# A change to a kernel

A Trainium2 kernel in raw Bass. Each change is traced through the code before it is run; then its result is given, and at the end why.

## The inputs

From the reference program:

~~~python
D_MODEL = 1024
BATCH = 1
SEQ = 256
DEPTH = 1
PLE_DIM = 256
EPS = 1e-6
GLA_HEADS = 4
GLA_DK = D_MODEL // 2 // GLA_HEADS
GLA_DV = D_MODEL // GLA_HEADS
GLA_RANK = 16
GLA_TAU = 16.0
GLA_CHUNK = 64
GLA_QK_W = GLA_HEADS * GLA_DK
GLA_V_W = GLA_HEADS * GLA_DV
ATT_GROUPS = ((128, 1), (512, 4), (2048, 16))
ATT_HEADS_PER_GROUP = 4
ATT_HEAD_DIM = 128
N_ATT_GROUPS = len(ATT_GROUPS)
N_ATT_HEADS = N_ATT_GROUPS * ATT_HEADS_PER_GROUP
ATT_W = ATT_HEADS_PER_GROUP * ATT_HEAD_DIM
ATT_BLOCK = 128
REL_BUCKETS = 32
REL_MAX_DIST = 2048
D_FF = 4 * D_MODEL
NEG_INF = -1e30
SPLIT_SIZES = (GLA_QK_W, GLA_QK_W, GLA_V_W, GLA_V_W, GLA_RANK,
               N_ATT_GROUPS * 3 * ATT_W, 2 * D_MODEL)
IN_COLS = sum(SPLIT_SIZES)
DEPTH_2 = 2
CHUNK = 64
N_MIXERS = 2
N_CONV_LAYERS = (DEPTH_2 + 1) // 2
N_MLA_LAYERS = DEPTH_2 // 2
D_FF_2 = 2816
FFN_RES_WEIGHT = 0.5
CONV_WIDTH = 31
N_HEADS = 8
QK_NOPE = 128
QK_ROPE = 64
V_HEAD = 128
Q_LORA = 512
KV_LORA = 256
Q_BLOCK = 128
def setup_inputs(seed=0):
    out = dict(first_inputs(seed))
    for name, value in second_inputs(seed + 1).items():
        if name != "x":
            out[name + "_2"] = value
    return out
def setup_inputs(seed=0):
    import zlib
    import numpy as np
    out = dict(_drawn_inputs(seed))
    spreads = {}
    factors = {'ln1': 3.483,
     'b_a': 3.555,
     'gla_gn': 7.559,
     'ln2': 3.054,
     'ln3': 54.508,
     'ffn_norm1_2': 5.117,
     'mix_norm_2': 4.343,
     'ffn_norm2_2': 5.973,
     'conv_norm_2': 4.15,
     'mla_q_norm_2': 8.0,
     'mla_kv_norm_2': 8.0,
     'final_norm_2': 8.084}
    for name, (base, spread) in spreads.items():
        noise = np.random.default_rng([zlib.crc32(name.encode()), seed]).standard_normal(out[name].shape)
        drawn = base * np.exp(spread * noise) if base else spread * noise
        out[name] = __import__('jax').numpy.asarray(drawn.astype(out[name].dtype))
    for name, factor in factors.items():
        out[name] = (out[name] * factor).astype(out[name].dtype)
    return out
~~~

## The kernel

This version passes the check below. Parts that the changes do not touch are left out, as marked.

~~~python
from contextlib import ExitStack
import numpy as np
import concourse.bass as bass
from concourse import mybir
F32 = mybir.dt.float32
F32R = mybir.dt.float32r
BF16 = mybir.dt.bfloat16
I32 = mybir.dt.int32
ACT = mybir.ActivationFunctionType
ALU = mybir.AluOpType
AX_X = mybir.AxisListType.X
P = 128
D = 1024
T = 256
NT = T // P
NC = D // P
EPS = 1e-6
W = 256
RING = 8
ROUND_AHEAD = 5
REST_AHEAD = 4
PLE = 256
GLA_H, GLA_DK, GLA_DV, GLA_RANK, GLA_CHUNK = 4, 128, 256, 16, 64
GLA_QK, GLA_V = GLA_H * GLA_DK, GLA_H * GLA_DV
ATT_GROUPS = ((128, 1), (512, 4), (2048, 16))
ATT_G, ATT_H, HD = 3, 4, 128
ATT_W = ATT_H * HD
REL_BUCKETS, REL_MAX_DIST = 32, 2048
NEG = -1e30
FF1, FF2 = 4 * D, 2816
CONV_W = 31
MLA_H, NOPE, ROPE, VH, Q_LORA, KV_LORA = 8, 128, 64, 128, 512, 256
MLA_CHUNK = 64
ROPE_THETA = 10000.0
BIAS_N = 384
SHIFTED = T + CONV_W - 1
COL_HA = 2 * GLA_QK + 2 * GLA_V
COL_ATT = COL_HA + GLA_RANK
COL_GATE = COL_ATT + ATT_G * 3 * ATT_W
GAINS = (("ln1", 8), ("ln2", 8), ("ln3", 8), ("gla_gn", 8), ("ln_f", 8), ("ffn_norm1_2", 16),
# ... lines 41 to 46 left out
GAIN_N = _n
COPIES = [(h, q) for h in range(4) for q in range(4)]
COPIES_ACT, COPIES_DVE, COPIES_POOL = COPIES[0:5], COPIES[5:12], COPIES[12:16]
SILENT = ("conv", "ffn1_up0", )
ATT_AT = {2: (64, 68, 72), 0: (32, 36, 44), 1: (40, 48, 56)}
GLA_AT = {("gla_k", 0): "z", ("gla_k", 1): "log", ("gla_v", 0): "cum", ("gla_v", 1): "q'", ("gla_v", 2): "kdec",
          ("gla_v", 3): "scores", ("att_q2", 0): "upd0", ("att_q2", 1): "upd2", ("att_k2", 0): "o",
          ("att_k2", 1): "on0", ("att_v2", 0): "on1", ("att_v2", 1): "oT", ("att_q0", 0): "og0", ("att_q0", 1): "og1"}
WIDE = (["gla_q", "gla_k", "gla_v", "hr", "w_out", "mlp1", "mlp2", "pw2", "w_o"] + [f"att_{w}{g}" for w in "qkv" for g in range(3)]
        + [f"ffn{n}_{w}{i}" for n in (1, 2) for w in ("up", "down") for i in range(2)])
TOKENS = {("gla_q", 1): "w_in", ("uq_nope", 1): "ckv", ("ffn2_up1", 1): "ffn2_up1"}
TABLES_AT = [(0, 2), (0, 4), (0, 6), (1, 3), (1, 5)]
PLE_REST = [("w_pp1", 0, 0), ("w_pg2", 0, 0), ("w_pg3", 0, 0), ("ffn1_up0", 0, 0)]
# ... lines 60 to 73 left out
def rope_table():
    half = ROPE // 2
    freq = (ROPE_THETA ** (-2.0 * np.arange(half) / ROPE)).astype(np.float32)
    out = np.zeros((P, 1 + P), np.float32)
    for m in range(P):
        out[m, 0] = freq[m % half]
        if m % ROPE < half:
            out[m + half, 1 + m] = -1.0
        else:
            out[m - half, 1 + m] = 1.0
    return out
def lin(const, coeff, i):
    return const if i is None or coeff == 0 else i * coeff + const
class Phase:
    def __init__(self, name, src, groups, kns, moving, evac, layout="F", width=W, loop=None):
        self.name, self.src, self.groups, self.kns = name, src, groups, kns
        self.moving, self.evac, self.layout, self.width, self.loop = moving, evac, layout, width, loop
        self.k0 = [sum(kns[:j]) for j in range(len(kns))]
    def segments(self):
        if self.loop is None:
            yield list(range(self.groups)), None
            return
        first, per, turns = self.loop
        yield list(range(first)), None
        yield list(range(first, first + per)), turns
        yield list(range(first + per * turns, self.groups)), None
    def halves(self, g):
        return self.name in WIDE and (g < self.groups - 1 or self.evac[0] in ("keep", "keep_tok"))
    def block(self, g, j):
        return self.block0 + g * len(self.kns) + j
def program(nc, a, out):
    with ExitStack() as ctx:
        def sb(name, shape, dt=F32):
            return ctx.enter_context(nc.sbuf_tensor(name, shape, dt))
        def sem(name):
            return ctx.enter_context(nc.semaphore(name))
        guard = nc.sbuf_tensor("plain", [P, 64, T], F32)
        plain = guard.__enter__()
        guard.__exit__(None, None, None)
        parts = sb("parts", [P, 32, 2, T], F32R)
        raw_guard = nc.sbuf_tensor("raw", [P, RING, 4, 2, W], F32)
# ... lines 115 to 122 left out
        t1 = sb("t1", [P, 2, T])
# ... lines 124 to 137 left out
        tri = sb("tri", [P, P])
        flip = sb("flip", [P, P])
        gain = sb("gain", [P, GAIN_N])
        taps = sb("taps", [P, 2 * P])
        quad = sb("quad", [P, 32])
        ropec = sb("ropec", [P, 1 + P])
        cos = sb("cos", [P, T])
        sin = sb("sin", [P, T])
        consts = sb("consts", [P, 3])
        gain_both = sb("gain_both", [P, NC])
        gain_sq = sb("gain_sq", [P, NC])
        blast = sb("blast", [P, 16])
        mask = sb("mask", [1, 2, P], BF16)
        sbias = sb("sbias", [P, 2, ATT_G, T])
        logit = sb("logit", [P, 9 * P])
        probT = work[:, :, :].rearrange("p a b -> p (a b)")[:, 0:9 * P]
        wa2 = sbias[0:GLA_RANK + 1, 1, 0:2, :].rearrange("p a b -> p (a b)")
        ha = sbias[0:32, 1, 2, :]
        stat = sb("stat", [P, 24])
        idle = sb("idle", [1, 1])
        gain_rows = logit[0:GAIN_N, 0:P]
        dw_rows = sbias[:, 0, 0, :]
        relrow = t1[0:REL_BUCKETS + 1, 0, 0:ATT_G * ATT_H]
        onehot = probT[0:REL_BUCKETS + 1, :]
        posi = t1[:, 1, :].bitcast(I32)
        bias_dram = nc.dram_tensor("bias_rows", (ATT_G, ATT_H, BIAS_N), F32, kind="Internal").ap()
        ps = ctx.enter_context(nc.psum_tensor("ps", [P, 2, 2, 512], F32))
        misc = ctx.enter_context(nc.psum_tensor("misc", [P, 4, 512], F32))
        misc_flat = misc[:, :, :].rearrange("p a b -> p (a b)")
        def units(u, n=1):
            return plain[:, u:u + n, :] if u < 64 else extra[:, u - 64:u - 64 + n, :]
        def unit(u):
            return units(u)[:, 0, :]
        def flat(u, n=1):
            return plain[:, u:u + n, :].rearrange("p a b -> p (a b)")
        def bcast(ap, n):
            return ap.unsqueeze(1).to_broadcast([P, n, ap.shape[-1]])
        relout = flat(56, 5)[0:ATT_H, 0:ATT_G * BIAS_N]
        def rows(ap):
            return ap.rearrange("(k p) n -> p k n", p=P)
        def cols(ap, at=0, width=W):
            v = rows(ap)
            return lambda g, k, n: [(0, width, v[:, k:k + n, bass.ds(g * width + at, width)])]
        def pair_cols(a1, a2):
            v = rows(a1), rows(a2)
            return lambda g, k, n: [(0, W, v[g[1]][:, k:k + n, bass.ds(g[0] * W, W)])]
        def wide(ap, at, n):
            v = rows(ap)
            return lambda g, k, m: [(0, n, v[:, k:k + m, at:at + n])]
        def lora(ap, first, size, per_head, heads):
            v = ap.rearrange("(k p) h d -> p k h d", p=P)
            return lambda g, k, n: [(h * size, size, v[:, k:k + n, g * heads + h, first:first + size])
                                    for h in range(heads)]
# ... lines 191 to 194 left out
        def from_xa(k):
            return xa[:, k, :, :]
        def from_parts(c):
            return lambda k: parts[:, c + k, :, :]
        phases = []
        def add(*args, **kw):
            phases.append(Phase(*args, **kw))
# ... lines 202 to 228 left out
        def ffn(w, i, nxt):
            add(f"{w}_up{i}", pair_cols(a[f"{w}_w1_2"][i], a[f"{w}_w3_2"][i]), 2 * FF2 // W, K8,
                from_parts(22) if (w, i) == ("ffn1", 0) else from_xa, ("swiglu",), loop=(2, 4, 4))
            if nxt is None:
                add(f"{w}_down{i}", cols(a[f"{w}_w2_2"][i]), 4, K22, from_parts(0), ("out",), layout="T")
            else:
                add(f"{w}_down{i}", cols(a[f"{w}_w2_2"][i]), 4, K22, from_parts(0), ("resid", 0.5, nxt))
# ... lines 236 to 257 left out
        GATES = {"func": 1, "swiglu": 0.5, "glu": 0.5}
# ... lines 259 to 277 left out
        after = {"w_out": "mlp1", "mlp2": "w_pg", "pw2": "ffn2_up0", "ffn1_down0": "pw1", "ffn2_down0": "ffn1_up1",
                 "ffn1_down1": "mla_a", "w_o": "ffn2_up1"}
# ... lines 280 to 287 left out
        pair_of = {"w_out": "mlp1", "mlp2": "w_pg", **{f"w_pp{g}": "ln_f" for g in range(4)}, "ffn1_down0": "pw1", "pw2": "ffn2_up0",
                   "ffn2_down0": "ffn1_up1", "ffn1_down1": "mla_a", "w_o": "ffn2_up1"}
        norm_at = {"gla_q": "w_in", "mlp1": "mlp1", "w_pg0": "w_pg", "ffn1_up0": "ln_f", "pw1": "pw1",
                   "ffn2_up0": "ffn2_up0", "ffn1_up1": "ffn1_up1", "mla_a": "mla_a", "ffn2_up1": "ffn2_up1",
                   "ha": "w_in"}
        del norm_at["gla_q"]
        glu = units(8, 4).rearrange("p (s c) t -> p s c t", s=2)
        gains_turned = misc[:, 3, T + P:T + P + GAIN_N]
        conv_last = ps[:, 1 - by["pw1"].group0 % 2, 0, 0:T]
        def conv_out(i, c):
            return conv_last if (i, c) == (3, 1) else misc[:, i, c * T:(c + 1) * T]
        conv_ss = ps[:, by["pw1"].group0 % 2, 0, T:2 * T]
        def shifted(i):
            return flat(13 + 9 * (i % 2), 9)[:, 0:8 * SHIFTED].rearrange("p (c q t) -> p c q t", c=2, q=4)
        def shift_copy(i, h, q):
            at = CONV_W - 1 - h
            return shifted(i)[32 * h:32 * h + 32, :, q, at:at + T], glu[32 * q:32 * q + 32, i % 2, :, :]
        def conv_w(c):
            return flat(44 + 4 * c if c < 5 else 31 + 4 * (c - 5), 4).rearrange("p (m q n) -> p m q n", m=8, q=4)
        def conv_taps(c):
            tq = taps[:, c // 4 * P:(c // 4 + 1) * P].rearrange("p (m g) -> p m g", m=8)
            return tq[:, :, 4 * (c % 4):4 * (c % 4) + 4].unsqueeze(3).to_broadcast([P, 8, 4, 32])
        x_tok = flat(44, 8).rearrange("p (t n) -> p t n", t=NT)
        out_tok = flat(52, 8).rearrange("p (t n) -> p t n", t=NT)
        gain_row = flat(60, 4)
        def bias_of(h, t):
            b = sbias[:, h % 2, :, :]
            return bass.AP(b.tensor, b.offset + (t + 1) * P - 1, [list(b.ap[0]), [T, ATT_G], [-1, (t + 1) * P]])
        def softmax_places(ng, par):
            n, par = ng * P, par % 3
            at = par * 3 * P
            return (logit[:, at:at + n], logit[:, at + n:at + 3 * n], probT[:, at:at + n],
                    probT[:, at + n:at + 3 * n], stat[:, 8 * par:8 * par + 6])
        def logit_banks(ng, par):
            if ng == 1:
                return misc[:, par % 2, 0:P], misc[:, par % 2, P:3 * P]
            return misc[:, 0, 0:ng * P], misc_flat[:, 512:512 + 2 * ng * P]
        def probT_banks(ng, par):
            if ng == 1:
                return misc[:, 2 + par % 2, 0:P], misc[:, 2 + par % 2, P:3 * P]
            return logit_banks(ng, par)
# ... lines 329 to 354 left out
        ready = sem("ready")
        gate_in = sem("gate_in")
        gate_out = sem("gate_out")
        new_x = sem("new_x")
        squared = sem("squared")
        summed = sem("summed")
        norm_sum = sem("norm_sum")
        norm_root = sem("norm_root")
        norm_read = sem("norm_read")
        kept = sem("kept")
        const_ready = sem("const_ready")
        ple_high = sem("ple_high")
        ident_ready = sem("ident_ready")
        s_ln1 = sem("s_ln1")
        s_x2 = sem("s_x2")
        dve = sem("dve")
        actq = sem("actq")
        pool = sem("pool")
        s_pe = sem("s_pe")
        s_dv = sem("s_dv")
        s_ac = sem("s_ac")
        order = {"pe": {}, "dv": {}, "ac": {}}
        def name_steps(engine, names):
            for n in names:
                order[engine][n] = len(order[engine]) + 1
        def heads(*stages):
            return [f"mla{i - late}.{name}" for i in range(MLA_H + 4) for name, late in stages if 0 <= i - late < MLA_H]
        name_steps("pe", ["ln1T"] + [f"xT{c}" for c in range(4)]
                   + ["w_in.tokT", "gainT", "rel", "z", "cum", "scores", "koutT", "upd0", "upd1", "upd2", "o", "oT", "att0.qk0", "att0.qk"]
                   + [n for h in range(3) for n in (f"att{h}.pT", f"att{h}.pv", f"att{h + 1}.qk0", f"att{h + 1}.qk")]
                   + ["att3.pT", "att3.pv", "pT", "tapsT", "conv0", "conv1", "conv2", "conv3a", "conv3", "rope_k", "rope_q0", "rope_q1", "ckv.tokT"]
                   + heads(("qk", 0), ("pT", 2), ("pv", 3)) + ["ffn2_up1.tokT", "xtok0", "xtok1"])
        name_steps("dv", ["ln1", "gain", "rel", "z", "abs", "log", "b", "blast", "gla_in", "attn"]
                   + ["st0", "st1", "st2", "trig", "on0", "on1", "setup", "og"]
                   + [f"att{h}.{s}" for h in range(ATT_H) for s in ("max", "norm", "o")]
                   + ["ple_in", "lnf_gain", "taps", "lnf0", "lnf1", "lnf2", "lnf3", "glu0", "glu1", "glu2", "glu3"] + ["convn0a"] + [f"convn{i}" for i in range(4)]
                   + ["rope_k", "rope_q0", "rope_q1"]
                   + heads(("max", 0), ("norm", 1)) + ["outsum", "out"])
        name_steps("ac", ["log", "expb", "expd", "ktok", "o", "oroot", "trig"]
# ... lines 394 to 396 left out
        def pe_did(e, n):
            e.wait_ge(s_pe, order["pe"][n])
        def dv_did(e, n):
            e.wait_ge(s_dv, order["dv"][n])
        def ac_did(e, n):
            e.wait_ge(s_ac, order["ac"][n])
        def locate(s):
            return blocks[s]
# ... lines 405 to 446 left out
        def _(pe):
            mm = nc.tensor.matmul
            def product_group(p, g, i, per, first, part=None):
# ... lines 450 to 455 left out
                for j in range(len(p.kns)) if part is None else part:
# ... lines 457 to 459 left out
                    F = p.layout == "F"
                    def operands(kk, c):
                        mov, w = p.moving(p.k0[j] + kk), wsplit[:, slot, kk, :, :]
                        cut = slice(c * P, (c + 1) * P)
                        wh, wl = [w[:, h, cut] if F else w[:, h, :] for h in range(2)]
                        mh, ml = [mov[:, h, :] if F else mov[:, h, cut] for h in range(2)]
                        return mov, w, wh, wl, mh, ml
                    def high(kk, c, end):
                        mov, w, wh, _, mh, _ = operands(kk, c)
                        still, both = (wh, mov) if F else (mh, w)
                        return mm(ps[:, bank, c, :], still, both.rearrange("p h t -> p (h t)"),
                                  start=p.k0[j] + kk == 0, stop=end, skip_group_check=True)
                    def low(kk, c, end):
                        _, _, wh, wl, mh, ml = operands(kk, c)
                        still, moves = (wl, mh) if F else (ml, wh)
                        return mm(ps[:, bank, c, T:2 * T], still, moves, start=False, stop=end, skip_group_check=True)
# ... lines 476 to 478 left out
                    def input_there(kk, c):
                        if first and c == 0:
                            pe.wait_ge(ready, p.ready + p.k0[j] + kk + 1)
# ... lines 482 to 536 left out
            def norm_sum_step(name):
                q, n = pairs[name]
                pe.wait_ge(summed, q + n)
                if norms[name] >= 1:
                    pe.wait_ge(norm_root, norms[name])
                mm(misc[:, 3, 0:T], ones[:, :], acc[:, 0, :], start=True, stop=True,
                   skip_group_check=True).then_inc(norm_sum, 1)
            def transpose_to(dst, src, n=P):
                return nc.tensor.transpose(dst, src, ident[0:n, 0:n])
# ... lines 546 to 558 left out
            def input_sum(q):
                pe.wait_ge(squared, q + 1)
                for c in range(2):
                    last = mm(misc[:, 3, 0:T], ones[:, :], sq[:, q % 2, c, :], start=(q == 0 and c == 0),
                              stop=(q == 3 and c == 1), skip_group_check=True)
                last.then_inc(summed, 1)
                if q == 3:
                    pe.wait_ge(summed, 4)
                    pe.sem_inc(norm_sum, 1)
            def token_roots(name):
                pe.wait_ge(norm_root, norms[name] + 1)
                for t in range(NT):
                    last = transpose_to(misc[:, 3, T + t:T + t + 1], root[0:1, t * P:(t + 1) * P], 1)
                last.then_inc(s_pe, 1)
            def relative_bias():
                pe.wait_ge(s_setup, 16 * 6)
                for g in range(ATT_G):
                    last = mm(misc[0:ATT_H, g, 0:BIAS_N],
                              relrow[:, g * ATT_H:(g + 1) * ATT_H], onehot[:, g * BIAS_N:(g + 1) * BIAS_N],
                              start=True, stop=True)
                last.then_inc(s_pe, 1)
            def gla_step(k):
# ... lines 581 to 624 left out
                if k == "o":
# ... lines 626 to 631 left out
                    for t in range(NT):
                        for h in range(GLA_H):
                            at = t * D + h * GLA_DV
                            for n in range(max(1, 2 * t), 2 * t + 2):
                                r = (n % 2) * GLA_CHUNK
                                last = mm(misc_flat[r:r + GLA_CHUNK, at:at + GLA_DV],
                                          plain[:, h, n * GLA_CHUNK:(n + 1) * GLA_CHUNK],
                                          plain[:, 52 + (n - 1) * GLA_H + h, :],
                                          start=False, stop=True, skip_group_check=True)
                    last.then_inc(s_pe, 1)
                if k == "oT":
                    dv_did(pe, "on1")
                    for h in range(GLA_H):
                        for vh in range(2):
                            for t in range(NT):
                                at = (2 * h + vh) * T + t * P
                                last = transpose_to(misc_flat[:, at:at + P], unit(24 + 4 * t + h)[:, vh * P:(vh + 1) * P])
                    last.then_inc(s_pe, 1)
            def attend(name, step, ng, qk, value, masked=False, par=0):
                l0, l1, p0, p1, _ = softmax_places(ng, par)
                if step == "qk":
                    o0, o1 = logit_banks(ng, par)
                    if masked:
                        places = [o0[:, 0:P], o1[:, 0:T]]
                        for n, (q, k) in enumerate(qk(0)):
                            for t in range(NT):
                                mm(places[t], q[:, t * P:(t + 1) * P], k[:, 0:(t + 1) * P], start=(n == 0 and t == 0),
                                   stop=False, skip_group_check=True)
                        for t in range(NT):
                            last = mm(places[t][:, t * P:(t + 1) * P], mask[:, 0, :], mask[:, 1, :], start=False,
                                      stop=True, skip_group_check=True)
                    for t in range(0 if masked else NT):
                        for g in range(ng):
                            o = o1[:, g * T:(g + 1) * T] if t else o0[:, g * P:(g + 1) * P]
                            q, k = qk(g)[0]
                            last = mm(o, q[:, t * P:(t + 1) * P], k[:, 0:(t + 1) * P], start=True, stop=True,
                                      skip_group_check=True)
                        if t == 0:
                            last.then_inc(s_pe, 1)
                    last.then_inc(s_pe, 1)
                if step == "pT":
                    dv_did(pe, f"{name}.norm")
                    o0, o1 = probT_banks(ng, par)
                    for o, l, tiles in ((o0, l0, ng), (o1, l1, 2 * ng)):
                        for n in range(tiles):
                            last = transpose_to(o[:, n * P:(n + 1) * P], l[:, n * P:(n + 1) * P])
                    last.then_inc(s_pe, 1)
                if step == "pv":
                    ac_did(pe, f"{name}.pT")
                    o = misc[:, 3, 0:T] if ng > 1 else ps[:, 0, par % 2, 0:T]
                    for g in range(ng):
                        mm(o[:, 0:P], value(g, 0), p0[:, g * P:(g + 1) * P], start=(g == 0), stop=False,
                           skip_group_check=True)
                    for g in range(ng):
                        for t in range(NT):
                            n = 2 * g + t
                            last = mm(o[:, P:T], value(g, t), p1[:, n * P:(n + 1) * P],
                                      start=False, stop=(g == ng - 1 and t == 1), skip_group_check=True)
                    last.then_inc(s_pe, 1)
            def att_head(h, step):
                if step == "qk":
                    if h == 0:
                        pe.wait_ge(kept, by["att_v1"].kept0 + 2)
                        dv_did(pe, "og")
                if step == "pv" and h:
                    dv_did(pe, f"att{h - 1}.o")
                attend(f"att{h}", step, ATT_G, lambda g: [(unit(ATT_AT[g][0] + h), unit(ATT_AT[g][1] + h))],
                       lambda g, t: unit(ATT_AT[g][2] + 2 * (h // 2) + t)[:, (h % 2) * P:(h % 2) * P + P])
# ... lines 700 to 714 left out
            def key_turn():
                pe.wait_ge(kept, by["mla_kr"].kept0 + 1)
                mm(misc[:, 2, 0:T], ropec[:, 1:1 + P], plain[:, 6, :], start=True, stop=True).then_inc(s_pe, 1)
            def query_turns():
                pe.wait_ge(kept, by["uq_rope"].kept0 + 2)
                for n in range(2):
                    for c in range(2):
                        last = mm(misc[:, n, c * T:(c + 1) * T], ropec[:, 1:1 + P], plain[:, 28 + 2 * n + c, :],
                                  start=(c == 0), stop=(c == 1), skip_group_check=True)
                    last.then_inc(s_pe, 1)
            def mla_head(h, step):
                if step == "qk" and h in (0, 4):
                    dv_did(pe, f"rope_q{h // 4}")
                if step == "qk" and h >= 2:
                    ac_did(pe, f"mla{h - 2}.exp")
                if step == "pv":
                    if h < 2:
                        pe.wait_ge(kept, by["ukv_v"].kept0 + 4)
                    else:
                        pe.wait_ge(ready, by["w_o"].ready + h - 1)
                r = (h % 2) * ROPE
                attend(f"mla{h}", step, 1,
                       lambda g: [(plain[:, 20 + h, :], plain[:, 32 + h, :]),
                                  (plain[r:r + ROPE, 28 + h // 2, :], plain[r:r + ROPE, 6, :])],
                       lambda g, t: plain[:, 40 + 2 * (h // 2) + t, (h % 2) * P:(h % 2) * P + P],
                       masked=True, par=h)
            def tokens_of_x(t):
                if t == 0:
                    pe.wait_ge(new_x, new_x_at["ffn2_up1"] + 4)
                for k in range(NC):
                    last = transpose_to(misc_flat[:, t * D + k * P:t * D + (k + 1) * P], x[:, k, t * P:(t + 1) * P])
                last.then_inc(s_pe, 1)
            for p in phases:
                for groups, turns in p.segments():
                    if turns is not None:
                        with pe.Fori(0, turns) as i:
                            for g in groups:
                                product_group(p, g, i, len(groups), False)
                        continue
                    for g in groups:
                        if p.name == "ukv_v" and g < 3:
                            mla_head(g, "qk")
                        product_group(p, g, None, 0, g == 0, part=[1] if p.name == "w_o" and g == 0 else None)
                        if p.name == "mla_a" and g == 2:
                            norm_sum_step("cq")
                        if p.name == "uq_rope" and g == 0:
# ... lines 761 to 814 left out
        def _(act):
            act_fn = nc.scalar.activation
            mine = [0]
            def step(ins):
                mine[0] += 1
                ins.then_inc(actq, 1)
                act.wait_ge(actq, mine[0])
            sides = [0]
            def load_table(func):
                act_fn(idle[0:1, :], ident[0:1, 0:1], func)
            def settle():
                sides[0] += 1
                act.wait_ge(s_ac, sides[0])
            def round_block(p, g, j, s0, i):
                slot, kn = s0 % RING, p.kns[j]
                act.wait_ge(raw_landed[slot], lin(landed[s0], 16, i))
                nc.scalar.copy(wsplit[:, slot, 0:kn, 0, 0:p.width], raw[:, slot, 0:kn, 1, 0:p.width]
                               ).then_inc(hi_done, 1)
            def ahead(p, g, j, i):
                s = p.block(g, j) + ROUND_AHEAD
                if i is None:
                    if s < len(blocks):
                        round_block(*locate(s), s, None)
                else:
                    o = g * len(p.kns) + j + ROUND_AHEAD
                    round_block(p, o // len(p.kns), o % len(p.kns), s, i)
            def shift_copies(n):
                dv_did(act, f"glu{n}")
                act.wait_ge(pads_zero, 1)
                if n >= 2:
                    pe_did(act, f"conv{n - 2}")
                for h, q in COPIES_ACT:
                    last = nc.scalar.copy(*shift_copy(n, h, q))
                last.then_inc(copied_act, 1)
            def take_lohalf(p, g, i, per):
                G = p.group0 + g
                act.wait_ge(used, lin(p.block(g, len(p.kns) - 1) + 1, RING if i is not None else 0, i))
                if G >= 2:
                    act.wait_ge(val_done, lin(G - 1, per, i))
                nc.scalar.copy(lohalf[:, G % 2, :, :], ps[:, G % 2, :, T:2 * T]).then_inc(lohalf_done, 1)
# ... lines 855 to 869 left out
            def norm_step(name, features=D):
                n = norms[name]
                act.wait_ge(norm_sum, n + 1)
                if n >= 1:
                    act.wait_ge(norm_read, n)
                last = act_fn(root[:, :], conv_ss if name == "conv" else misc[:, 3, 0:T], ACT.Sqrt, bias=consts[:, 2:3] if name == "ln_f" else consts[:, 0:1], scale=1.0 / features)
                last.then_inc(norm_root, 1)
            def evacuate(p, g, i, per):
# ... lines 878 to 880 left out
                if kind == "func":
                    n = p.gate0 + g
                    act.wait_ge(gate_in, n + 1)
                    act_fn(units(p.evac[2] + 2 * g, 2), t1[:, :, :], p.evac[1]).then_inc(gate_out, 1)
                if kind in ("swiglu", "glu") and g % 2 == 0:
                    n = p.gate0 + g // 2
# ... lines 887 to 934 left out
            def attend(name, ng, what, par=0):
                l0, l1, p0, p1, st = softmax_places(ng, par)
                if what == "exp":
                    dv_did(act, f"{name}.max")
                    o0, o1 = logit_banks(ng, par) if ng == 1 else (l0, l1)
                    act_fn(l0, o0, ACT.Exp, bias=st[:, 2:3], accum_out=st[:, 4:5])
                    act_fn(l1, o1, ACT.Exp, bias=st[:, 3:4], accum_out=st[:, 5:6]).then_inc(s_ac, 1)
                    settle()
                if what == "pT":
                    pe_did(act, f"{name}.pT")
                    o0, o1 = probT_banks(ng, par)
                    nc.scalar.copy(p0, o0)
                    nc.scalar.copy(p1, o1).then_inc(s_ac, 1)
                    settle()
# ... lines 949 to 974 left out
            def angles():
                dv_did(act, "trig")
                act_fn(sin[:, :], gained[:, 0, :], ACT.Sin, scale=0.5)
                act_fn(cos[:, :], gained[:, 1, :], ACT.Sin, scale=-0.5, bias=consts[:, 1:2]).then_inc(s_ac, 1)
                settle()
# ... lines 980 to 1062 left out
        def _(v):
            vec = nc.vector
            TT, TS, STT = vec.tensor_tensor, vec.tensor_scalar, vec.scalar_tensor_tensor
            mine = [0]
            loop = [None, 0]
            halves = [0, 0]
            def step(ins):
                mine[0] += 1
                ins.then_inc(dve, 1)
                v.wait_ge(dve, lin(mine[0], loop[1], loop[0]))
            def done(name, ins):
                ins.then_inc(s_dv, 1)
                v.wait_ge(s_dv, order["dv"][name])
            def keep(p, g, ins):
                ins.then_inc(kept, 1)
                v.wait_ge(kept, p.kept0 + g + 1)
            def rest_block(p, g, j, s0, i):
                slot, kn = s0 % RING, p.kns[j]
                v.wait_ge(hi_done, lin(s0 + 1, RING, i))
                TT(wsplit[:, slot, 0:kn, 1, 0:p.width], raw[:, slot, 0:kn, 1, 0:p.width],
                   wsplit[:, slot, 0:kn, 0, 0:p.width].bitcast(F32), ALU.subtract).then_inc(lo_done, 1)
            def ahead(p, g, j, i):
                s = p.block(g, j) + REST_AHEAD
                if i is None:
                    if s < len(blocks):
                        rest_block(*locate(s), s, None)
                else:
                    o = g * len(p.kns) + j + REST_AHEAD
                    rest_block(p, o // len(p.kns), o % len(p.kns), s, i)
            def split_gained(dst, src, at, n, gain=gain):
                for c in range(n):
                    ins = TS(dst[:, c, 0, :], src[:, c, :], gain[:, at + c:at + c + 1], None, ALU.mult)
                step(ins)
                for c in range(n):
                    STT(dst[:, c, 1, :], src[:, c, :], gain[:, at + c:at + c + 1], dst[:, c, 0, :].bitcast(F32),
                        ALU.mult, ALU.subtract).then_inc(ready, 1)
                halves[0] += n
            def after_split():
                if halves[0]:
                    v.wait_ge(ready, lin(halves[0], halves[1], loop[0]))
            def split(dst, src, n):
                step(vec.tensor_copy(dst[:, :, 0, :], src))
                TT(dst[:, :, 1, :], src, dst[:, :, 0, :].bitcast(F32), ALU.subtract).then_inc(ready, n)
                halves[0] += n
            def norm_step(name, dst=rstd):
                v.wait_ge(norm_root, norms[name] + 1)
                vec.reciprocal(dst[:, :], root[:, :]).then_inc(norm_read, 1)
                v.wait_ge(norm_read, norms[name] + 1)
            def evacuate(p, g, i, per):
# ... lines 1112 to 1114 left out
                def taken():
                    if not p.halves(g):
                        v.sem_inc(val_done, 1)
# ... lines 1118 to 1135 left out
                if kind == "keep_sq":
                    name, c = ("cq" if g < 2 else "ckv"), g % 2
                    TT(units(2 * g, 2), total, r2, ALU.mult).then_inc(new_x, 1)
                    v.wait_ge(new_x, new_x_at[name] + c + 1)
                    taken()
# ... lines 1141 to 1149 left out
                if kind == "func":
                    n = p.gate0 + g
                    if n >= 1:
                        v.wait_ge(gate_out, n)
                    TT(t1[:, :, :], total, r2, ALU.mult).then_inc(gate_in, 1)
                    v.wait_ge(gate_in, n + 1)
                    taken()
                if kind in ("swiglu", "glu") and g % 2 == 0:
                    n = p.gate0 + g // 2
                    v.wait_ge(gate_out, lin(n, per // 2, i))
                    TT(t1[:, :, :], total, r2, ALU.mult).then_inc(gate_in, 1)
                    v.wait_ge(gate_in, lin(n + 1, per // 2, i))
                    taken()
                if kind in ("swiglu", "glu") and g % 2 == 1:
# ... lines 1164 to 1168 left out
                    if kind == "glu":
# ... lines 1170 to 1177 left out
                        for h, q in COPIES_DVE:
                            ins = vec.tensor_copy(*shift_copy(n, h, q))
                        ins.then_inc(copied_dve, 1)
                    else:
                        step(TT(t2[:, :, :], total, gated[:, :, :], ALU.mult))
# ... lines 1183 to 1248 left out
            def ple_rest(c):
                v.wait_ge(ple_high, c + 1)
                for k in (2 * c, 2 * c + 1):
                    STT(parts[:, 22 + k, 1, :], x[:, k, :], gain_both[:, k:k + 1], parts[:, 22 + k, 0, :].bitcast(F32),
                        ALU.mult, ALU.subtract).then_inc(ready, 1)
                halves[0] += 2
                if c == 3:
                    add_squares("ln_f", 4)
            def conv_weights(c):
                if c == 0:
                    v.wait_ge(const_ready, 1)
                    v.wait_ge(used, by["ffn1_down0"].block0)
                TT(conv_w(c), quad[:, :].unsqueeze(1).unsqueeze(1).to_broadcast([P, 8, 4, 32]), conv_taps(c),
                   ALU.mult).then_inc(conv_w_dve, 1)
# ... lines 1263 to 1285 left out
            def scale_residual(c):
                at = GAIN_AT["ln_f"] + 2 * c
                for k in range(2):
                    ins = STT(x[:, 2 * c + k, :], x[:, 2 * c + k, :], gain[:, at + k:at + k + 1], rstd2[:, :],
                              ALU.mult, ALU.mult)
                done(f"lnf{c}", ins)
# ... lines 1292 to 1354 left out
            def attend(name, ng, what, dst=None, par=0):
                l0, l1, _, _, st = softmax_places(ng, par)
                if what == "max":
                    o0, o1 = logit_banks(ng, par)
                    def three(ap):
                        return ap.rearrange("p (g j) -> p g j", g=ng)
                    if ng > 1:
                        h = int(name[3:])
                        v.wait_ge(s_bias[h % 2], 16 * (h // 2 + 1))
                        pe_did(v, f"{name}.qk0")
                        step(TT(three(l0), three(o0), bias_of(h, 0), ALU.add))
                        vec.tensor_reduce(st[:, 0:1], l0, AX_X, ALU.max)
                        pe_did(v, f"{name}.qk")
                        step(TT(three(l1), three(o1), bias_of(h, 1), ALU.add))
                        step(vec.tensor_reduce(st[:, 1:2], l1, AX_X, ALU.max))
                    else:
                        pe_did(v, f"{name}.qk")
                        vec.tensor_reduce(st[:, 0:1], o0, AX_X, ALU.max)
                        step(vec.tensor_reduce(st[:, 1:2], o1, AX_X, ALU.max))
                    done(f"{name}.max", TS(st[:, 2:4], st[:, 0:2], -1.0, None, ALU.mult))
                if what == "norm":
                    ac_did(v, f"{name}.exp")
                    step(vec.reciprocal(st[:, 0:2], st[:, 4:6]))
                    TS(l0, l0, st[:, 0:1], None, ALU.mult)
                    done(f"{name}.norm", TS(l1, l1, st[:, 1:2], None, ALU.mult))
                if what == "o":
                    pe_did(v, f"{name}.pv")
                    done(f"{name}.o", vec.tensor_copy(dst, misc[:, 3, 0:T]))
            def head_out(h):
                pe_did(v, f"mla{h}.pv")
                split(parts[:, h:h + 1, :, :], ps[:, 0, h % 2:h % 2 + 1, 0:T], 1)
            def rope_keys():
                pe_did(v, "rope_k")
                step(TT(t1[:, 0, :], misc[:, 2, 0:T], sin[:, :], ALU.mult))
                step(TT(plain[:, 6, :], plain[:, 6, :], cos[:, :], ALU.mult))
                done("rope_k", TT(plain[:, 6, :], plain[:, 6, :], t1[:, 0, :], ALU.add))
            def rope_queries(n):
                pe_did(v, f"rope_q{n}")
                q = units(28 + 2 * n, 2)
                step(TT(t1[:, :, :], misc[:, n, :].rearrange("p (k t) -> p k t", k=2), bcast(sin[:, :], 2),
                        ALU.mult))
                step(TT(q, q, bcast(cos[:, :], 2), ALU.mult))
                done(f"rope_q{n}", TT(q, q, t1[:, :, :], ALU.add))
            pe_did(v, "ln1T")
            done("ln1", vec.tensor_copy(gain[:, 0:NC], ps[:, 0, 0, 0:NC]))
            for c in range(4):
                v.wait_ge(new_x, c + 1)
                after_split()
                split_gained(xa[:, 2 * c:2 * c + 2, :, :], x[:, 2 * c:2 * c + 2, :], 2 * c, 2)
                if c == 1:
                    for s in range(2):
                        rest_block(*locate(s), s, None)
            for s in range(2, REST_AHEAD):
                rest_block(*locate(s), s, None)
            def relative_bias():
                pe_did(v, "rel")
                for g in range(ATT_G):
                    ins = vec.tensor_copy(relout[:, g * BIAS_N:(g + 1) * BIAS_N], misc[0:ATT_H, g, 0:BIAS_N])
                done("rel", ins)
            def angles():
                ang, turn = val[:, 0, :], val[:, 1, :]
                v.wait_ge(s_setup, 16 * 6)
                step(vec.tensor_copy(ang, posi))
                step(TS(ang, ang, ropec[:, 0:1], None, ALU.mult))
                step(TS(turn, ang, 1.0 / TWO_PI, MAGIC, ALU.mult, ALU.add))
                step(TS(turn, turn, MAGIC, None, ALU.subtract))
                step(STT(ang, turn, -PI_A, ang, ALU.mult, ALU.add))
                step(STT(ang, turn, -PI_B, ang, ALU.mult, ALU.add))
                step(STT(gained[:, 0, :], turn, -PI_C, ang, ALU.mult, ALU.add))
                done("trig", STT(gained[:, 1, :], gained[:, 0, :], -1.0, gained[:, 0, :], ALU.mult, ALU.max))
            def sine_and_cosine():
                ang, turn = val[:, 0, :], val[:, 1, :]
                ac_did(v, "trig")
                step(STT(turn, sin[:, :], 2.0, cos[:, :], ALU.mult, ALU.mult))
                step(TT(ang, sin[:, :], sin[:, :], ALU.mult))
                step(TS(cos[:, :], ang, -2.0, 1.0, ALU.mult, ALU.add))
                done("setup", vec.tensor_copy(sin[:, :], turn))
# ... lines 1432 to 1556 left out
        def _(pl):
            gp = nc.gpsimd
            mine = [0]
            def step(ins):
                mine[0] += 1
                ins.then_inc(pool, 1)
                pl.wait_ge(pool, mine[0])
            step(gp.memset(ident[:, :], 0.0))
            step(gp.affine_select(out=ident[:, :], in_=ident[:, :], compare_op=ALU.not_equal, fill=1.0, base=0,
                                  pattern=[[-1, P]], channel_multiplier=1))
            pl.sem_inc(ident_ready, 1)
            step(gp.memset(flip[:, :], 0.0))
            step(gp.affine_select(out=flip[:, :], in_=flip[:, :], compare_op=ALU.not_equal, fill=1.0,
                                  base=1 - P, pattern=[[1, P]], channel_multiplier=1))
            step(gp.memset(relrow[REL_BUCKETS:REL_BUCKETS + 1, :], 1.0))
            step(gp.memset(consts[:, 0:1], EPS))
            for n, value in ((0, 1.0), (1, NEG)):
                first = slice(0, MLA_CHUNK) if n == 0 else slice(MLA_CHUNK, P)
                step(gp.memset(mask[:, n, :], 0.0))
                step(gp.memset(mask[:, n, first], value))
            step(gp.memset(consts[:, 1:2], TWO_PI / 4))
            step(gp.memset(consts[:, 2:3], EPS * EPS))
            step(gp.memset(ha, 1.0))
            step(gp.memset(tri[:, :], 1.0 / 16.0))
            step(gp.affine_select(out=tri[:, :], in_=tri[:, :], compare_op=ALU.is_ge, fill=0.0, base=0,
                                  pattern=[[1, P]], channel_multiplier=-1))
            step(gp.memset(tri[0:GLA_CHUNK, GLA_CHUNK:P], 0.0))
            step(gp.memset(quad[:, :], 0.0))
            for q in range(4):
                step(gp.affine_select(out=quad[:, :], in_=quad[:, :], compare_op=ALU.not_equal, fill=1.0,
                                      base=-32 * q, pattern=[[-1, 32]], channel_multiplier=1))
            gp.memset(ones[:, :], 1.0).then_inc(const_ready, 1)
            def shift_copies(n):
                dv_did(pl, f"glu{n}")
                if n >= 2:
                    pe_did(pl, f"conv{n - 2}")
                for h, q in COPIES_POOL:
                    last = gp.tensor_copy(*shift_copy(n, h, q))
                last.then_inc(copied_pool, 1)
                pl.wait_ge(copied_pool, n + 1)
            def conv_weights(c):
                gp.tensor_tensor(conv_w(c), quad[:, :].unsqueeze(1).unsqueeze(1).to_broadcast([P, 8, 4, 32]),
                                 conv_taps(c), ALU.mult).then_inc(conv_w_ready, 1)
            for name, (q0, n) in pairs.items():
                if name == "mlp1":
                    dv_did(pl, "rel")
                    pl.dma_start(bias_dram.rearrange("g h j -> h g j"), relout.rearrange("h (g j) -> h g j", g=ATT_G)
                                 ).then_inc(s_rel, 16)
                    pl.wait_ge(s_rel, 16)
                    pe_did(pl, "z")
                    for h in range(ATT_H):
                        if h >= 2:
                            dv_did(pl, f"att{h - 2}.max")
                        src = bass.AP(bias_dram.tensor, h * BIAS_N,
                                      [[1, P], [ATT_H * BIAS_N, ATT_G], [1, T]])
                        pl.dma_start(sbias[:, h % 2, :, :], src).then_inc(s_bias[h % 2], 16)
                if name == "w_pg":
                    pe_did(pl, "att3.pv")
                    pl.dma_start(units(64, 2), a["p"][0, 0].rearrange("(t p) n -> p t n", p=P)).then_inc(s_p, 16)
                    step(gp.memset(dw_rows, 0.0))
                    dw = a["conv_w_dw_2"][0].rearrange("j (h g c) -> h g j c", h=2, c=32)
                    for h in range(2):
                        for m in range(8):
                            nt = min(4, CONV_W - 4 * m)
                            pl.dma_start(dw_rows[16 * m:16 * m + 16, h * P:h * P + 32 * nt].rearrange(
                                "g (j c) -> g j c", j=nt), dw[h, :, 4 * m:4 * m + nt, :]).then_inc(s_dw, 16)
                if name == "conv":
                    dv_did(pl, "taps")
                    pl.wait_ge(used, by["pw1"].block0)
                    for i in range(2):
                        gp.memset(shifted(i)[:, :, :, 0:CONV_W - 1], 0.0)
                        last = gp.memset(shifted(i)[:, :, :, SHIFTED - 3:SHIFTED], 0.0)
                    last.then_inc(pads_zero, 1)
                    pl.wait_ge(pads_zero, 1)
                    shift_copies(0)
                    for c in range(5, NC):
                        conv_weights(c)
                    pl.wait_ge(conv_w_ready, NC - 5)
                    shift_copies(1)
                if name == "w_in":
                    continue
                pl.wait_ge(norm_sum, norms[name])
                if name not in ("w_in", "conv"):
                    continue
                for c in range(n):
                    q = q0 + c
                    pl.wait_ge(squared, q + 1)
                    if name == "conv" and c == 3:
                        pl.wait_ge(norm_sum, norms[name] + 1)
                        pl.sem_inc(summed, 1)
                    elif c == 0:
                        gp.tensor_tensor(acc[:, 0, :], sq[:, q % 2, 0, :], sq[:, q % 2, 1, :], ALU.add
                                         ).then_inc(summed, 1)
                    else:
                        pl.wait_ge(summed, q)
                        step(gp.tensor_tensor(acc[:, 1, :], sq[:, q % 2, 0, :], sq[:, q % 2, 1, :], ALU.add))
                        gp.tensor_tensor(acc[:, 0, :], acc[:, 0, :], acc[:, 1, :], ALU.add).then_inc(summed, 1)
                    if name == "conv" and c < 2:
                        pl.wait_ge(summed, q + 1)
                        shift_copies(c + 2)
TWO_PI = 6.283185307179586
MAGIC = 12582912.0
PI_A = 6.28125
PI_B = float(np.float32(round((TWO_PI - PI_A) * 2 ** 18) / 2 ** 18))
PI_C = float(np.float32(TWO_PI - PI_A - PI_B))
_INS = ["x", "p", "ln1", "w_in", "w_a2", "b_a", "gla_gn", "w_o_gla", "w_o_attn", "w_out", "ln2", "w_mlp1", "w_mlp2",
# ... lines 1663 to 1666 left out
def kernel(**inputs):
# ... lines 1668 to 1676 left out
    for name, arr in given.items():
        arrays[f"in_{name}_dram"] = arr
        args[name] = nc.dram_tensor(f"in_{name}_dram", arr.shape, _mybir.dt.from_np(arr.dtype),
                                    kind="ExternalInput").ap()
    out = nc.dram_tensor("out_0_dram", (1, T, D), _mybir.dt.float32, kind="ExternalOutput").ap()
# ... lines 1682 to 1685 left out
~~~

## The check

Each version is built for the chip and then run in the instruction-level simulator with its race detector on. The run must end, and the outputs must be finite and agree with the reference within bounds. A version can fail by a data race, a semaphore race, a deadlock, NaN or inf, wrong values, a read of memory that it has not written, or a refusal by the build. The simulator fills memory that was never written with NaN and refuses most reads of bytes that still belong to an earlier tile.

## Change 1, to the kernel above

~~~diff
--- before.py
+++ after.py
@@ -147,7 +147,6 @@
         gain_both = sb("gain_both", [P, NC])
         gain_sq = sb("gain_sq", [P, NC])
         blast = sb("blast", [P, 16])
-        mask = sb("mask", [1, 2, P], BF16)
         sbias = sb("sbias", [P, 2, ATT_G, T])
         logit = sb("logit", [P, 9 * P])
         probT = work[:, :, :].rearrange("p a b -> p (a b)")[:, 0:9 * P]
@@ -307,6 +306,9 @@
         def conv_taps(c):
             tq = taps[:, c // 4 * P:(c // 4 + 1) * P].rearrange("p (m g) -> p m g", m=8)
             return tq[:, :, 4 * (c % 4):4 * (c % 4) + 4].unsqueeze(3).to_broadcast([P, 8, 4, 32])
+        turned_q = [unit(48 + h) for h in range(MLA_H)]
+        turned_k = [unit(56), unit(57)]
+        MARK_ROWS = ((P // 2, 3 * P // 4), (0, P // 4))
         x_tok = flat(44, 8).rearrange("p (t n) -> p t n", t=NT)
         out_tok = flat(52, 8).rearrange("p (t n) -> p t n", t=NT)
         gain_row = flat(60, 4)
@@ -365,6 +367,7 @@
         const_ready = sem("const_ready")
         ple_high = sem("ple_high")
         ident_ready = sem("ident_ready")
+        marks_set = sem("marks_set")
         s_ln1 = sem("s_ln1")
         s_x2 = sem("s_x2")
         dve = sem("dve")
@@ -655,11 +658,8 @@
                         places = [o0[:, 0:P], o1[:, 0:T]]
                         for n, (q, k) in enumerate(qk(0)):
                             for t in range(NT):
-                                mm(places[t], q[:, t * P:(t + 1) * P], k[:, 0:(t + 1) * P], start=(n == 0 and t == 0),
-                                   stop=False, skip_group_check=True)
-                        for t in range(NT):
-                            last = mm(places[t][:, t * P:(t + 1) * P], mask[:, 0, :], mask[:, 1, :], start=False,
-                                      stop=True, skip_group_check=True)
+                                last = mm(places[t], q[:, t * P:(t + 1) * P], k[:, 0:(t + 1) * P],
+                                          start=(n == 0 and t == 0), stop=(n == 1), skip_group_check=True)
                     for t in range(0 if masked else NT):
                         for g in range(ng):
                             o = o1[:, g * T:(g + 1) * T] if t else o0[:, g * P:(g + 1) * P]
@@ -732,10 +732,9 @@
                         pe.wait_ge(kept, by["ukv_v"].kept0 + 4)
                     else:
                         pe.wait_ge(ready, by["w_o"].ready + h - 1)
-                r = (h % 2) * ROPE
                 attend(f"mla{h}", step, 1,
                        lambda g: [(plain[:, 20 + h, :], plain[:, 32 + h, :]),
-                                  (plain[r:r + ROPE, 28 + h // 2, :], plain[r:r + ROPE, 6, :])],
+                                  (turned_q[h], turned_k[h % 2])],
                        lambda g, t: plain[:, 40 + 2 * (h // 2) + t, (h % 2) * P:(h % 2) * P + P],
                        masked=True, par=h)
             def tokens_of_x(t):
@@ -1387,14 +1386,22 @@
                 pe_did(v, "rope_k")
                 step(TT(t1[:, 0, :], misc[:, 2, 0:T], sin[:, :], ALU.mult))
                 step(TT(plain[:, 6, :], plain[:, 6, :], cos[:, :], ALU.mult))
-                done("rope_k", TT(plain[:, 6, :], plain[:, 6, :], t1[:, 0, :], ALU.add))
+                v.wait_ge(marks_set, 1)
+                for odd in range(2):
+                    half = slice(odd * ROPE, (odd + 1) * ROPE)
+                    ins = TT(turned_k[odd][half, :], plain[half, 6, :], t1[half, 0, :], ALU.add)
+                done("rope_k", ins)
             def rope_queries(n):
                 pe_did(v, f"rope_q{n}")
                 q = units(28 + 2 * n, 2)
                 step(TT(t1[:, :, :], misc[:, n, :].rearrange("p (k t) -> p k t", k=2), bcast(sin[:, :], 2),
                         ALU.mult))
                 step(TT(q, q, bcast(cos[:, :], 2), ALU.mult))
-                done(f"rope_q{n}", TT(q, q, t1[:, :, :], ALU.add))
+                for odd in range(2):
+                    half = slice(odd * ROPE, (odd + 1) * ROPE)
+                    first = 48 + 4 * n + odd
+                    ins = TT(plain[half, first:first + 3:2, :], q[half, :, :], t1[half, :, :], ALU.add)
+                done(f"rope_q{n}", ins)
             pe_did(v, "ln1T")
             done("ln1", vec.tensor_copy(gain[:, 0:NC], ps[:, 0, 0, 0:NC]))
             for c in range(4):
@@ -1570,10 +1577,6 @@
                                   base=1 - P, pattern=[[1, P]], channel_multiplier=1))
             step(gp.memset(relrow[REL_BUCKETS:REL_BUCKETS + 1, :], 1.0))
             step(gp.memset(consts[:, 0:1], EPS))
-            for n, value in ((0, 1.0), (1, NEG)):
-                first = slice(0, MLA_CHUNK) if n == 0 else slice(MLA_CHUNK, P)
-                step(gp.memset(mask[:, n, :], 0.0))
-                step(gp.memset(mask[:, n, first], value))
             step(gp.memset(consts[:, 1:2], TWO_PI / 4))
             step(gp.memset(consts[:, 2:3], EPS * EPS))
             step(gp.memset(ha, 1.0))
@@ -1636,6 +1639,13 @@
                 if name == "w_in":
                     continue
                 pl.wait_ge(norm_sum, norms[name])
+                if name == "mla_a":
+                    step(gp.memset(units(48, MLA_H + 2), 0.0))
+                    for odd, marks in enumerate(MARK_ROWS):
+                        for t, r in enumerate(marks):
+                            step(gp.memset(plain[r:r + 1, 48 + odd:48 + MLA_H:2, t * P:t * P + MLA_CHUNK], 1.0))
+                            step(gp.memset(plain[r:r + 1, 56 + odd, t * P + MLA_CHUNK:(t + 1) * P], NEG))
+                    pl.sem_inc(marks_set, 1)
                 if name not in ("w_in", "conv"):
                     continue
                 for c in range(n):
~~~

### Trace

1. Hunks in order.
- `mask` ([1, 2, P] BF16) is no longer allocated.
- `turned_q` (units 48..55), `turned_k` (units 56, 57) and `MARK_ROWS` ((64, 96), (0, 32)) are defined.
- Semaphore `marks_set` is added.
- The masked `qk` step drops its two mask matmuls, and `last` and `stop=(n == 1)` move to the remaining ones.
- `mla_head` uses the new operands over 128 rows.
- `rope_keys` and `rope_queries` write into the new units.
- Pool loses the mask memsets and gains memsets of units 48..57, the marks and `sem_inc(marks_set, 1)` under `name == "mla_a"`.

2. Allocation. `plain` is entered and exited before `parts`, so both can take the same 64 KiB: 64·256·4 = 65536 bytes, and 32·2·256·4 = 65536 bytes. Unit u is then `parts[:, u//2, u%2, :]`, and units 48..57 are parts 24..28. Removing `mask` frees a little and nothing grows.

3. Mask arithmetic. Even head: data in rows 0..63, marks in rows 64 (t=0) and 96 (t=1). The query operand holds 1.0 in columns t·128..t·128+63. The key operand holds NEG in t·128+64..t·128+127. For t=0, queries 0..63 meet keys 64..127 with 1·NEG. Row 96 is zero in query columns 0..127, so it adds 0. For t=1, queries 128..191 meet keys 192..255 through row 96, and row 64 is zero in those query columns. That matches the removed product: ones in the first 64 queries times NEG in the last 64 keys of the diagonal block. Odd heads use rows 0 and 32 and data rows 64..127, with the same result. All other rows are zeroed by `gp.memset(units(48, MLA_H + 2), 0.0)`, so no NaN enters the 128-row contraction.

4. Head mapping. The old head h read unit 28+h//2, rows (h%2)·64. In the new code, n=0, odd=0 gives first=48, slice 48:51:2, so units 48 and 50 take the lower halves of units 28 and 29: heads 0 and 2. n=0, odd=1 gives 49, 51: heads 1 and 3. The last, n=1, odd=1, gives first=53, units 53 and 55 from the upper halves of units 30 and 31: heads 5 and 7. `turned_q[h]` is `unit(48 + h)`, which agrees. Keys: `turned_k[odd][half, :]` takes the same half of unit 6 that the old `plain[r:r + ROPE, 6, :]` read. Output [64, 2, 256] matches both inputs.

5. Could the data writes erase the marks? Even units are written only in rows 0..63 and marks sit in 64 and 96. Odd units are written in 64..127 and marks sit in 0 and 32. They are disjoint. The mark slices 48:56:2 and 49:56:2 hold four units each, ending in 54 and 55, so every query unit is marked and unit 56 is untouched by them.

6. Operand rules. Memset starts are 0, 32, 64 and 96, all SBUF and F32 on Pool. The Vector adds start at 0 or 64 in both inputs and output, so the Trainium skill's hazard of two SBUF inputs in different quadrants (VectorE: DVE Perf Modes) does not arise. The matmul operands are both F32 with 128 rows.

7. PSUM bits. For h, `misc[:, h%2, 0:P]` and `P:3P` share a bank. n=0, t=0 starts and clears the bank's bits; n=0, t=1 finds clear bits and overwrites; both n=1 matmuls accumulate. This agrees with the accumulation rule in the Trainium skill's PSUM page. The removed mask matmuls also had `start=False`, so nothing that cleared bits is lost. `last` is now the n=1, t=1 matmul and is followed by one `last.then_inc(s_pe, 1)`, since `range(0 if masked else NT)` is empty. The count in `order["pe"]` stays one per head.

8. Producer order. Each Pool memset goes through `step`, which waits on its own completion, and `pl.sem_inc(marks_set, 1)` follows. Zeroing therefore finishes before marks. Vector runs `v.wait_ge(marks_set, 1)` before the first write to units 56 and 57, and `rope_q0`, `rope_q1` come later in its named order. PE runs `dv_did(pe, f"rope_q{h // 4}")` at h = 0 and 4; that value is above `rope_k`'s, so marks, keys and queries are covered. Within each pair of adds only the second increments; Vector is strict FIFO and the two write different places. Their inputs were closed by `step` waits.

9. Is Pool too early for units 48..57? Earlier users: `conv_w(1)`..`conv_w(4)` reach 48..63, and `parts[:, 22 + k]` from `ple_rest` covers units 44..59. Pool first passes `pl.wait_ge(norm_sum, norms[name])`, which covers the norm before `mla_a`, that of `ffn1_up1`, whose squares come out of `ffn2_down0`. PE issues that norm's sum after the conv and `ffn1_up0` matmuls, and matmuls complete in program order. Vector writes there were consumed by those matmuls. Closed for these users.

10. Do later users collide? The ffn down phases read `from_parts(0)` with K22, units 0..43, so Pool may write beside `ffn1_up1` and `ffn1_down1`. MLA keeps units 0..6, 20..39 and 40..47. `head_out(h)` writes parts 0..7, units 0..15. `x_tok` (44..51) and `out_tok` (52..59) overlap the new units. `tokens_of_x(0)` waits for `new_x_at["ffn2_up1"] + 4`, after `w_o`, so after all `qk` steps on PE. The lines filling `x_tok` and `out_tok` are left out; their source transposes come after that wait. Where the normalised `cq` and `ckv` parts lie is also left out; units 7..19 are free in the printed lines, and nothing printed puts them in 48..57.

11. Can `marks_set` deadlock? Pool needs only `norm_sum` at the count before `mla_a`, reached before phase `mla_a` can run. That PE increment depends on no new wait. `marks_set` has one increment and one wait value, so no other increment can satisfy it. `"mla_a"` is a value in `pair_of`, so the loop visits it.

12. Removed parts. The mask's memsets had no semaphore beyond Pool's self-counted `pool`, which `step` tracks, so no target shifts. No printed use of `mask` remains.

13. Weighing. No fault follows from the printed lines. The riskiest new access is Pool's zeroing of units 48..57, which alias parts 24..28. It is closed by `pl.wait_ge(norm_sum, norms[name])` against earlier readers and by `v.wait_ge(marks_set, 1)` towards the Vector writes. The residual risk is an unseen placement in those units. The forecast is a pass.

Verdict before the run: it passes the check (chance of passing: 86 in 100).

### Result

The version passed the check. It also gave the right result on a Trainium2 chip.

## Why change 1 passed

A near version failed with a data race:

~~~text
RaceCondition: Single-core race (core 0)
WRITE(parts) without proper synchronization with prior op WRITE(plain) which is Pool instruction #75, but this WRITE is only synchronized with Pool instructions through #74.
Prior Instruction I-15632 :  PL Memset wait:S[norm_sum]>=9 out=[dt.float32@plain_set+1792:[[16384, 128], [1, 2560]]] mode=Const constant=0  update:S[pool]++1
Current Instruction I-14518 : DVE TensorTensor out=[dt.float32r@parts_set:R[DVE_tmp_14523][[16384, 128], [512, 2], [1, 256]]] in=[dt.float32@work_set:[[1280, 128], [1, 512]], dt.float32@parts_set:R[DVE_tmp_14513][[16384, 128], [512, 2], [1, 256]]] op=AluOpType.subtract  update:S[ready]+=2
~~~

From that version to this one:

~~~diff
--- before.py
+++ after.py
@@ -307,6 +307,6 @@
             tq = taps[:, c // 4 * P:(c // 4 + 1) * P].rearrange("p (m g) -> p m g", m=8)
             return tq[:, :, 4 * (c % 4):4 * (c % 4) + 4].unsqueeze(3).to_broadcast([P, 8, 4, 32])
-        turned_q = [unit(7 + h) for h in range(MLA_H)]
-        turned_k = [unit(15), unit(16)]
+        turned_q = [unit(48 + h) for h in range(MLA_H)]
+        turned_k = [unit(56), unit(57)]
         MARK_ROWS = ((P // 2, 3 * P // 4), (0, P // 4))
         x_tok = flat(44, 8).rearrange("p (t n) -> p t n", t=NT)
@@ -1400,5 +1400,5 @@
                 for odd in range(2):
                     half = slice(odd * ROPE, (odd + 1) * ROPE)
-                    first = 7 + 4 * n + odd
+                    first = 48 + 4 * n + odd
                     ins = TT(plain[half, first:first + 3:2, :], q[half, :, :], t1[half, :, :], ALU.add)
                 done(f"rope_q{n}", ins)
@@ -1641,9 +1641,9 @@
                 pl.wait_ge(norm_sum, norms[name])
                 if name == "mla_a":
-                    step(gp.memset(units(7, MLA_H + 2), 0.0))
+                    step(gp.memset(units(48, MLA_H + 2), 0.0))
                     for odd, marks in enumerate(MARK_ROWS):
                         for t, r in enumerate(marks):
-                            step(gp.memset(plain[r:r + 1, 7 + odd:7 + MLA_H:2, t * P:t * P + MLA_CHUNK], 1.0))
-                            step(gp.memset(plain[r:r + 1, 15 + odd, t * P + MLA_CHUNK:(t + 1) * P], NEG))
+                            step(gp.memset(plain[r:r + 1, 48 + odd:48 + MLA_H:2, t * P:t * P + MLA_CHUNK], 1.0))
+                            step(gp.memset(plain[r:r + 1, 56 + odd, t * P + MLA_CHUNK:(t + 1) * P], NEG))
                     pl.sem_inc(marks_set, 1)
                 if name not in ("w_in", "conv"):
~~~

The easiest break is where the ten zeroed units lie. `plain` is released before `parts` is allocated, and the message treats the two as the same memory. By the shapes, unit u is then half of part u//2. Pool's zeroing memset before the marks is held only by `pl.wait_ge(norm_sum, norms[name])`, and Vector waits on `marks_set` only in `rope_keys`. Any Vector write to those units in between is unordered with Pool.

The near version used `units(7, MLA_H + 2)`. Its message shows this: Memset at `plain_set+1792` (7·256), 2560 elements (ten units), against a DVE subtract into `parts` that adds 2 to `ready`, known to follow Pool only through #74. Units 7..16 are halves of parts 3..8. The DVE write has register addressing and fits the swiglu split inside the loop of `ffn1_up1`, likely, since the lines of that evacuation are left out. The down phase reads `from_parts(0)` over K22, parts 0..21, which is units 0..43.

`units(48, MLA_H + 2)` gives units 48..57, parts 24..28, outside that range. The later direction is closed by `v.wait_ge(marks_set, 1)` and `dv_did(pe, f"rope_q{h // 4}")`. The deciding rule comes from the message: two writes to the same bytes need an ordering, and here none existed. The placement comes from the code.

The trace in hindsight. Step 10 decided it: the down phases read parts 0..21, units 0..43, so units 48..57 lie beside them. Step 2 had the alias right, and steps 8 and 9 the waits.

Step 10 is false in "units 7..19 are free in the printed lines". `head_out` writes parts 0..7, units 0..15, K22 covers units 0..43, and `glu` is units 8..11. The near version's race on units 7..16 shows the cost.

Step 9 rested partly on left-out lines for where the norm's sum is issued. It also omits earlier users of these units, such as `relout` at 56..60 and the GLA operands at `plain[:, 52 + ...]`. The pass settles these for the simulator, along with the left-out placement of `cq` and `ckv`; the chip run gave the right result.

To carry over. When a change places early-zeroed scratch in memory that another name aliases, convert the units to the other name's indices and check every writer between the early wait and the first ordered use, including loop writes with register addresses.
